# Ordering of the ScalarE sum-of-squares passes over their throw-away outputs, after the output projection and in the last normalisation

A Trainium2 kernel in raw Bass, reviewed for correctness before it was run.

## The reference

~~~python
import math
import jax
import jax.numpy as jnp
from jax import lax
import numpy as np
D_MODEL = 2048
BATCH = 1
SEQ = 256
DEPTH = 1
HEAD_DIM = 128
N_FOX_HEADS = 8
N_MOBA_HEADS = 8
FOX_WIDTH = N_FOX_HEADS * HEAD_DIM
MOBA_WIDTH = N_MOBA_HEADS * HEAD_DIM
MIX_WIDTH = FOX_WIDTH + MOBA_WIDTH
FOX_Q_BLOCK = 128
MOBA_BLOCK = 256
MOBA_TOPK = 3
MOBA_Q_CHUNK = 32
REL_BUCKETS = 32
REL_MAX_DIST = 128
N_GROUPS = 4
EXPERTS_PER_GROUP = 4
N_EXPERTS = N_GROUPS * EXPERTS_PER_GROUP
EXPERT_TOPK = 2
D_EXPERT = 512
EPS = 1e-6
NEG = -1e30
kernel_name = 'hymba_fox_moba_hmoe_layer'
def rmsnorm(x, g):
    xf = x.astype(jnp.float32)
    y = xf * lax.rsqrt(jnp.mean(xf * xf, axis=-1, keepdims=True) + EPS)
    return (y * g.astype(jnp.float32)).astype(x.dtype)
def rel_bucket(dist):
    max_exact = REL_BUCKETS // 2
    d = jnp.maximum(dist, 0)
    log_ratio = jnp.log(jnp.maximum(d, 1).astype(jnp.float32) / max_exact) / math.log(REL_MAX_DIST / max_exact)
    large = max_exact + (log_ratio * (REL_BUCKETS - max_exact)).astype(jnp.int32)
    large = jnp.minimum(large, REL_BUCKETS - 1)
    return jnp.where(d < max_exact, d, large)
def fox_attention(q, k, v, log_f):
    B, H, S, dh = q.shape
    c = jnp.cumsum(log_f, axis=-1)
    key_pos = jnp.arange(S)
    scale = dh ** -0.5
    def block(qb):
        start = qb * FOX_Q_BLOCK
        q_blk = lax.dynamic_slice_in_dim(q, start, FOX_Q_BLOCK, axis=2)
        c_blk = lax.dynamic_slice_in_dim(c, start, FOX_Q_BLOCK, axis=2)
        q_pos = start + jnp.arange(FOX_Q_BLOCK)
        s = jnp.einsum('bhqd,bhkd->bhqk', q_blk, k).astype(jnp.float32) * scale
        s = s + (c_blk[..., :, None] - c[..., None, :])
        s = jnp.where(key_pos[None, :] <= q_pos[:, None], s, NEG)
        p = jax.nn.softmax(s, axis=-1)
        return jnp.einsum('bhqk,bhkd->bhqd', p.astype(v.dtype), v)
    out = lax.map(block, jnp.arange(S // FOX_Q_BLOCK))
    return jnp.moveaxis(out, 0, 2).reshape(B, H, S, dh)
def moba_attention(q, k, v, rel_table):
    B, H, S, dh = q.shape
    nb = -(-S // MOBA_BLOCK)
    pad = nb * MOBA_BLOCK - S
    k_blocks = jnp.pad(k, ((0, 0), (0, 0), (0, pad), (0, 0))).reshape(B, H, nb, MOBA_BLOCK, dh)
    v_blocks = jnp.pad(v, ((0, 0), (0, 0), (0, pad), (0, 0))).reshape(B, H, nb, MOBA_BLOCK, dh)
    k_mean = jnp.mean(k_blocks, axis=3)
    n_sel = min(MOBA_TOPK, nb)
    scale = dh ** -0.5
    blk_off = jnp.arange(MOBA_BLOCK)
    b_ix = jnp.arange(B)[:, None, None, None]
    h_ix = jnp.arange(H)[None, :, None, None]
    def chunk(ci):
        start = ci * MOBA_Q_CHUNK
        own = start // MOBA_BLOCK
        q_c = lax.dynamic_slice_in_dim(q, start, MOBA_Q_CHUNK, axis=2)
        q_pos = start + jnp.arange(MOBA_Q_CHUNK)
        gate = jnp.einsum('bhqd,bhnd->bhqn', q_c, k_mean).astype(jnp.float32)
        gate = jnp.where(jnp.arange(nb) < own, gate, NEG)
        _, idx = lax.top_k(gate, n_sel)
        valid = idx < own
        k_sel = k_blocks[b_ix, h_ix, idx]
        v_sel = v_blocks[b_ix, h_ix, idx]
        k_own = lax.dynamic_index_in_dim(k_blocks, own, axis=2, keepdims=False)
        v_own = lax.dynamic_index_in_dim(v_blocks, own, axis=2, keepdims=False)
        pos_sel = idx[..., None] * MOBA_BLOCK + blk_off
        pos_own = own * MOBA_BLOCK + blk_off
        s_sel = jnp.einsum('bhqd,bhqkld->bhqkl', q_c, k_sel).astype(jnp.float32) * scale
        s_sel = s_sel + rel_table[h_ix[..., None], rel_bucket(q_pos[:, None, None] - pos_sel)].astype(jnp.float32)
        s_sel = jnp.where(valid[..., None], s_sel, NEG)
        s_own = jnp.einsum('bhqd,bhld->bhql', q_c, k_own).astype(jnp.float32) * scale
        s_own = s_own + rel_table[:, rel_bucket(q_pos[:, None] - pos_own[None, :])][None].astype(jnp.float32)
        s_own = jnp.where(pos_own[None, :] <= q_pos[:, None], s_own, NEG)
        s_all = jnp.concatenate([s_sel.reshape(B, H, MOBA_Q_CHUNK, n_sel * MOBA_BLOCK), s_own], axis=-1)
        p = jax.nn.softmax(s_all, axis=-1).astype(v.dtype)
        p_sel = p[..., :n_sel * MOBA_BLOCK].reshape(B, H, MOBA_Q_CHUNK, n_sel, MOBA_BLOCK)
        p_own = p[..., n_sel * MOBA_BLOCK:]
        return (jnp.einsum('bhqkl,bhqkld->bhqd', p_sel, v_sel)
                + jnp.einsum('bhql,bhld->bhqd', p_own, v_own))
    out = lax.map(chunk, jnp.arange(S // MOBA_Q_CHUNK))
    return jnp.moveaxis(out, 0, 2).reshape(B, H, S, dh)
def hier_moe(h, w_group_router, b_group_router, w_expert_router, b_expert_router, w_gate, w_up, w_down):
    B, S, D = h.shape
    t = h.reshape(B * S, D)
    g_logits = (t @ w_group_router).astype(jnp.float32) + b_group_router.astype(jnp.float32)
    p_group = jax.nn.softmax(g_logits, axis=-1)
    group = jnp.argmax(g_logits, axis=-1)
    p_top_group = jnp.take_along_axis(p_group, group[:, None], axis=-1)
    e_logits = jnp.einsum('td,dge->tge', t, w_expert_router).astype(jnp.float32) + b_expert_router.astype(jnp.float32)
    e_logits = jnp.take_along_axis(e_logits, group[:, None, None], axis=1)[:, 0]
    p_exp = jax.nn.softmax(e_logits, axis=-1)
    top_p, top_i = lax.top_k(p_exp, EXPERT_TOPK)
    top_p = top_p / jnp.sum(top_p, axis=-1, keepdims=True)
    within = jnp.sum(jax.nn.one_hot(top_i, EXPERTS_PER_GROUP, dtype=jnp.float32) * top_p[..., None], axis=1)
    combine = jax.nn.one_hot(group, N_GROUPS, dtype=jnp.float32)[:, :, None] * within[:, None, :] * p_top_group[:, :, None]
    combine = combine.reshape(-1, N_EXPERTS).astype(h.dtype)
    hid = jax.nn.silu(jnp.einsum('td,edf->tef', t, w_gate)) * jnp.einsum('td,edf->tef', t, w_up)
    y = jnp.einsum('tef,efd->td', hid * combine[:, :, None], w_down)
    return y.reshape(B, S, D)
def setup_inputs(seed: int = 0) -> dict:
    key = jax.random.key(seed)
    ks = jax.random.split(key, 20)
    f32 = jnp.float32
    L = DEPTH
    nrm = jax.random.normal
    x = nrm(ks[0], (BATCH, SEQ, D_MODEL), f32)
    attn_norm_g = 1.0 + 0.02 * nrm(ks[1], (L, D_MODEL), f32)
    w_qkv = nrm(ks[2], (L, D_MODEL, 3 * MIX_WIDTH), f32) * D_MODEL ** -0.5
    w_fg = nrm(ks[3], (L, D_MODEL, N_FOX_HEADS), f32) * (0.1 * D_MODEL ** -0.5)
    w_in = jnp.concatenate([w_qkv, w_fg], axis=-1)
    b_forget = 4.0 + 0.5 * nrm(ks[4], (L, N_FOX_HEADS), f32)
    fox_out_norm_g = 1.0 + 0.02 * nrm(ks[5], (L, FOX_WIDTH), f32)
    moba_out_norm_g = 1.0 + 0.02 * nrm(ks[6], (L, MOBA_WIDTH), f32)
    rel_bias = 0.5 * nrm(ks[7], (N_MOBA_HEADS, REL_BUCKETS), f32)
    w_out = nrm(ks[8], (L, MIX_WIDTH, D_MODEL), f32) * MIX_WIDTH ** -0.5
    ffn_norm_g = 1.0 + 0.02 * nrm(ks[9], (L, D_MODEL), f32)
    w_group_router = nrm(ks[10], (L, D_MODEL, N_GROUPS), f32) * D_MODEL ** -0.5
    b_group_router = 0.01 * nrm(ks[11], (L, N_GROUPS), f32)
    w_expert_router = nrm(ks[12], (L, D_MODEL, N_GROUPS, EXPERTS_PER_GROUP), f32) * D_MODEL ** -0.5
    b_expert_router = 0.01 * nrm(ks[13], (L, N_GROUPS, EXPERTS_PER_GROUP), f32)
    w_gate = nrm(ks[14], (L, N_EXPERTS, D_MODEL, D_EXPERT), f32) * D_MODEL ** -0.5
    w_up = nrm(ks[15], (L, N_EXPERTS, D_MODEL, D_EXPERT), f32) * D_MODEL ** -0.5
    w_down = nrm(ks[16], (L, N_EXPERTS, D_EXPERT, D_MODEL), f32) * D_EXPERT ** -0.5
    final_norm_g = 1.0 + 0.02 * nrm(ks[17], (D_MODEL,), f32)
    return {'x': x, 'attn_norm_g': attn_norm_g, 'w_in': w_in, 'b_forget': b_forget,
            'fox_out_norm_g': fox_out_norm_g, 'moba_out_norm_g': moba_out_norm_g, 'rel_bias': rel_bias,
            'w_out': w_out, 'ffn_norm_g': ffn_norm_g, 'w_group_router': w_group_router,
            'b_group_router': b_group_router, 'w_expert_router': w_expert_router,
            'b_expert_router': b_expert_router, 'w_gate': w_gate, 'w_up': w_up, 'w_down': w_down,
            'final_norm_g': final_norm_g}
def reference(x, attn_norm_g, w_in, b_forget, fox_out_norm_g, moba_out_norm_g, rel_bias, w_out, ffn_norm_g,
              w_group_router, b_group_router, w_expert_router, b_expert_router, w_gate, w_up, w_down,
              final_norm_g):
    B, S, _ = x.shape
    def to_heads(t, n):
        return t.reshape(B, S, n, HEAD_DIM).transpose(0, 2, 1, 3)
    def from_heads(t):
        return t.transpose(0, 2, 1, 3).reshape(B, S, -1)
    for l in range(DEPTH):
        h = rmsnorm(x, attn_norm_g[l])
        proj = h @ w_in[l]
        fox_qkv = proj[..., :3 * FOX_WIDTH]
        moba_qkv = proj[..., 3 * FOX_WIDTH:3 * MIX_WIDTH]
        f_logit = proj[..., 3 * MIX_WIDTH:]
        fq, fk, fv = [to_heads(t, N_FOX_HEADS) for t in jnp.split(fox_qkv, 3, axis=-1)]
        mq, mk, mv = [to_heads(t, N_MOBA_HEADS) for t in jnp.split(moba_qkv, 3, axis=-1)]
        log_f = jax.nn.log_sigmoid(f_logit.astype(jnp.float32) + b_forget[l].astype(jnp.float32)).transpose(0, 2, 1)
        fo = rmsnorm(from_heads(fox_attention(fq, fk, fv, log_f)), fox_out_norm_g[l])
        mo = rmsnorm(from_heads(moba_attention(mq, mk, mv, rel_bias)), moba_out_norm_g[l])
        x = x + jnp.concatenate([fo, mo], axis=-1) @ w_out[l]
        x = x + hier_moe(rmsnorm(x, ffn_norm_g[l]), w_group_router[l], b_group_router[l], w_expert_router[l],
                         b_expert_router[l], w_gate[l], w_up[l], w_down[l])
    return rmsnorm(x, final_norm_g)
_drawn_inputs = setup_inputs
def setup_inputs(seed=0):
    import zlib
    import numpy as np
    out = dict(_drawn_inputs(seed))
    spreads = {}
    factors = {'fox_out_norm_g': 11.647,
     'moba_out_norm_g': 11.44,
     'b_group_router': 27.175,
     'b_expert_router': 62.211,
     'final_norm_g': 7.968,
     'ffn_norm_g': 8.0}
    for name, (base, spread) in spreads.items():
        noise = np.random.default_rng([zlib.crc32(name.encode()), seed]).standard_normal(out[name].shape)
        drawn = base * np.exp(spread * noise) if base else spread * noise
        out[name] = jnp.asarray(drawn.astype(out[name].dtype))
    for name, factor in factors.items():
        out[name] = (out[name] * factor).astype(out[name].dtype)
    return out
~~~

## The kernel before

This version failed with a data race:

~~~text
RaceCondition: Single-core race (core 0)
WRITE(sqs) without proper synchronization with prior op WRITE(sqs) which is Activation instruction #236, but this WRITE is only synchronized with Activation instructions through #231.
Prior Instruction I-1419 : ACT Activation wait:S[x_added]>=1 out=[dt.float32@sqs_set:[[512, 128], [1, 512]], dt.float32@ssq_set+2:[[24, 128], [1, 1]]] in=[dt.float32@x_set:[[4096, 128], [1, 512]], 0, 1, 0] func=ActivationFunctionType.Square  update:S[squares]++1
Current Instruction I-1421 : ACT Activation wait:S[x_added]>=2 out=[dt.float32@sqs_set:[[512, 128], [1, 512]], dt.float32@ssq_set+6:[[24, 128], [1, 1]]] in=[dt.float32@x_set+2048:[[4096, 128], [1, 512]], 0, 1, 0] func=ActivationFunctionType.Square  update:S[squares]++1
~~~

Parts that the change does not touch are left out, as marked.

~~~python
from contextlib import ExitStack
import numpy as np
import concourse.bass as bass
from concourse import mybir
ALU = mybir.AluOpType
ACT = mybir.ActivationFunctionType
AX = mybir.AxisListType
F32 = mybir.dt.float32
F32R = mybir.dt.float32r
I32 = mybir.dt.int32
P = 128
T = 256
HALF = T // P
D = 2048
KD = D // P
HD = 128
HEADS = 16
FOX = 8
GROUP_H = 4
HEAD_GROUPS = HEADS // GROUP_H
NE = 16
F = 512
KF = F // P
CAP = 64
PAIRS = NE // 2
NG = 4
EG = NE // NG
EPS = 1e-6
NEG = -1e30
BUCKETS = 32
SCALE = HD ** -0.5
SLOT = 2048
RING = 6
MOE_RING = 16
EARLY = 6
KPS = SLOT // 512
FREE = 1
SLOTS_QKV = 3 * KD // KPS
SLOTS_IN = HEAD_GROUPS * SLOTS_QKV
SLOTS_OUT = (D // 512) * KD // KPS
SLOTS_PAIR = 2 * (2 * KD // KPS + KF * D // SLOT)
SLOTS_PASS = PAIRS * SLOTS_PAIR
N_HALVES = 2 * (SLOTS_IN + SLOTS_OUT)
SPLITS = 4
HALF_SLOT = SLOT // 2
assert SLOTS_QKV % RING == 0 and 2 * SLOTS_PAIR % MOE_RING == 0
COLS, C_N = {}, 0
# ... lines 48 to 52 left out
FIRST_COLS = COLS["onehot"].stop
NARROW = 96
def small_table(i):
# ... lines 56 to 64 left out
    put("window", np.tile(np.arange(CAP), (P, 1)))
    put("ramp", np.tile([4, 3, 2, 1], (P, 1)))
    put("steps", np.tile([CAP, 2 * CAP, 3 * CAP], (P, 1)))
# ... lines 68 to 73 left out
    put("bf", np.tile(i["b_forget"], (P, HALF)))
    put("rb", np.tile(np.concatenate([i["b_group_router"].reshape(-1), i["b_expert_router"].reshape(-1)]), (P, HALF)))
# ... lines 76 to 90 left out
def layer(nc, x_in, xT_in, small_in, w_in, w_out, w_gate, w_up, w_down, g_final, out):
    ctx = ExitStack()
    with ctx:
        def sem(name):
            return ctx.enter_context(nc.semaphore(name))
        start, attention = ExitStack(), ExitStack()
        def sb(name, shape, dt=F32, until=ctx):
            return until.enter_context(nc.sbuf_tensor(name, shape, dt))
# ... lines 99 to 109 left out
        gfin = sb("gfin", [P, D])
        sg = sb("sg", [P, F])
        hid = sb("hid", [P, F])
        hidT = sb("hidT", [P, KF, P])
        pickD = sb("pickD", [P, HALF, 2 * CAP])
        pickW = sb("pickW", [P, HALF, 2 * CAP])
        y_sum = sb("y_sum", [P, HALF, D])
        early_a = sb("early_a", [P, 4, SLOT])
        attention = ExitStack()
# ... lines 119 to 145 left out
        band_dram = nc.dram_tensor("band_dram", [HEADS, 384], F32)
        c_dram = nc.dram_tensor("c_dram", [HEADS, T], F32)
# ... lines 148 to 172 left out
        bank = [ctx.enter_context(nc.psum_tensor(f"bank{i}", [P, 512], F32)) for i in range(8)]
# ... lines 174 to 184 left out
        bias_ready = sem("bias_ready")
        squares = sem("squares")
        ms_ready, sd_ready = sem("ms_ready"), sem("sd_ready")
        small_pe, small_dve, small_act = sem("small_pe"), sem("small_dve"), sem("small_act")
# ... lines 189 to 209 left out
        gate_read, hid_ready = sem("gate_read"), sem("hid_ready")
        y_moved_act, y_moved_dve = sem("y_moved_act"), sem("y_moved_dve")
        out_ready, out_stored = sem("out_ready"), sem("out_stored")
        window_ready = sem("window_ready")
        dve_step, act_step = sem("dve_step"), sem("act_step")
        block = ctx.enter_context(nc.Block())
        w_in_v = w_in.rearrange("o (j k p) n -> (o p) j k n", p=P, k=KPS)
        w_out_v = w_out.rearrange("o (j k p) n -> (o p) j k n", p=P, k=KPS)
        w_gate_v = w_gate.rearrange("o e (j k p) f -> p (o e) j k f", p=P, k=KPS)
        w_up_v = w_up.rearrange("o e (j k p) f -> p (o e) j k f", p=P, k=KPS)
        w_down_v = w_down.rearrange("o e (k p) d -> p (o e) k d", p=P)
        gT_cols = COLS["gT"].start
        OUT_ORDER = [(kind, cb, 2 * kind + j) for kind in range(2) for cb in range(4) for j in range(2)]
        GATHER_BANKS = (6, 7, 4, 5)
        LAST_BANKS = (0, 1, 6, 7)
        LAST_ORDER = (0, 2, 1, 3)
        XT_BANK = {0: 4, 1: 6, 2: 0, 3: 2}
        OUT_BANKS = {(0, 0): 0, (0, 1): 2, (0, 2): 0, (0, 3): 2, (1, 0): 4, (1, 1): 6, (1, 2): 0, (1, 3): 2}
        def moe_slot(j):
            s = j % MOE_RING
            if s < EARLY:
                return early_a[:, s, :] if s < 4 else early_b[:, s - 4, :]
            s -= EARLY
            return ring[:, (SLOTS_IN + SLOTS_OUT + s) % RING, :] if s < RING else extra[:, s - RING, :]
        def tokens_of(cols):
            return cols.rearrange("p (k t) -> p k t", k=2)
        class Own:
            def __init__(self, eng, own):
                self.eng, self.own, self.n = eng, own, 0
            def __call__(self, ins):
                self.n += 1
                ins.then_inc(self.own, 1)
                self.eng.wait_ge(self.own, self.n)
        def half_block(n):
            s, part = divmod(n, 2)
            return s, s % RING, slice(part * HALF_SLOT, (part + 1) * HALF_SLOT)
        @block.sync
        def _(sp):
            def qkv_load(hg, s, first):
                b, j = divmod(s, KD // KPS)
                kind, half = divmod(hg, 2) if first else (hg // 2, hg % 2)
                col = kind * 3072 + half * 512 + b * 1024
                if not first or s >= RING:
                    sp.wait_ge(halves_split, 2 * (hg * SLOTS_QKV + s - RING + 1))
                sp.dma_start(ring[:, s % RING, :].rearrange("p (k n) -> p k n", k=KPS),
                             w_in_v[:, j, :, bass.ds(col, 512)]).then_inc(slot_in[s % RING], 16)
            sp.dma_start(small[:, 0:FIRST_COLS], small_in[:, 0:FIRST_COLS]).then_inc(first_loaded, 16)
            for c in range(4):
                sp.dma_start(xT[:, 4 * c:4 * c + 4, :], xT_in[:, 4 * c:4 * c + 4, :]).then_inc(xT_in_s[c], 16)
                if c < 3:
                    qkv_load(0, c, True)
                if c == 0:
                    sp.dma_start(small[:, FIRST_COLS:], small_in[:, FIRST_COLS:]).then_inc(small_loaded, 16)
            for s in range(3, SLOTS_QKV):
                qkv_load(0, s, True)
                if s == 4:
                    for h in range(HALF):
                        sp.dma_start(x[:, h, :], x_in[0, h * P:(h + 1) * P, :]).then_inc(x_loaded, 16)
            with sp.Fori(1, HEAD_GROUPS) as hg:
                for s in range(SLOTS_QKV):
                    qkv_load(hg, s, False)
            def moe_load(j, pair, j_in_pair):
                c, e = divmod(j_in_pair, 2)
                n = KD // KPS
                w, c = ((w_gate_v, c), (w_up_v, c - n), (w_down_v, c - 2 * n))[min(c // n, 2)]
                src = w[:, bass.ds(2 * pair + e, 1), c]
                dst = moe_slot(j)
                if w is w_down_v:
                    src = src.rearrange("p o d -> p (o d)")
                else:
                    dst, src = dst.rearrange("p (k f) -> p k f", k=KPS), src.rearrange("p o k f -> p (o k) f")
                sp.dma_start(dst, src).then_inc(moe_in[j % MOE_RING], 16)
            for i, (_, cb, j) in enumerate(OUT_ORDER):
                n = SLOTS_IN + i
                sp.wait_ge(halves_split, 2 * (n - RING + 1))
                sp.dma_start(ring[:, n % RING, :].rearrange("p (k n) -> p k n", k=KPS),
                             w_out_v[:, j, :, cb * 512:(cb + 1) * 512]).then_inc(slot_in[n % RING], 16)
                if i == 7:
                    sp.wait_ge(halves_used, 2 * SLOTS_IN)
                if i in (7, 9):
                    moe_load(i - 7, 0, i - 7)
                    moe_load(i - 6, 0, i - 6)
                if i == 12:
                    sp.wait_ge(pv_full, FREE + HEADS)
                    moe_load(4, 0, 4)
                    moe_load(5, 0, 5)
            def body_loads(body, base, first=False):
                for j in range(EARLY if first else 0, 2 * SLOTS_PAIR):
                    if not first or j >= MOE_RING:
                        sp.wait_ge(moe_used, base + (j - MOE_RING + 1))
                    elif j < EARLY + RING:
                        sp.wait_ge(halves_split, 2 * (SLOTS_IN + SLOTS_OUT - RING + 1 + j - EARLY))
                    else:
                        sp.wait_ge(halves_used, N_HALVES)
                    moe_load(j, 2 * body + j // SLOTS_PAIR, j % SLOTS_PAIR)
            body_loads(0, 0, True)
            with sp.Fori(1, PAIRS // 2) as body:
                body_loads(body, body * (2 * SLOTS_PAIR))
            sp.wait_ge(pass_ready, 1)
            passes = sp.value_load(n_pass[0:1, 0:1], min_val=1, max_val=T // CAP)
            with sp.If(passes > 1):
                with sp.Fori(1, passes) as p:
                    with sp.Fori(0, PAIRS // 2) as body:
                        body_loads(body, p * SLOTS_PASS + body * (2 * SLOTS_PAIR))
            for n in range(4):
                h, cols = n // 2, slice(n % 2 * (D // 2), (n % 2 + 1) * (D // 2))
                sp.wait_ge(out_ready, n + 1)
                sp.dma_start(out[0, h * P:(h + 1) * P, cols], x[:, h, cols]).then_inc(out_stored, 16)
            sp.wait_ge(out_stored, 16 * 4)
        @block.scalar
        def _(act):
            own = Own(act, act_step)
            for s in (exps_ready, gate_read, y_moved_act, t_moved):
                act.sem_inc(s, FREE)
            def root(k, cols=slice(0, 2)):
                act.wait_ge(ms_ready, k)
                nc.scalar.activation(sd[:, cols], ms[:, cols], ACT.Sqrt).then_inc(sd_ready, 1)
            def high(h, n):
                s, at, cols = half_block(n)
                done = 2 * SLOTS_QKV * h + n
                act.wait_ge(slot_in[at], 16 * (SLOTS_QKV // RING * h + s // RING + 1))
                if not (isinstance(h, int) and done < SPLITS):
                    act.wait_ge(halves_used, done - SPLITS + 1)
                nc.scalar.activation(w_hi[:, n % SPLITS, :], ring[:, at, cols], ACT.Copy).then_inc(halves_hi, 1)
            act.wait_ge(first_loaded, 16)
            for k in range(KD):
                if k % 4 == 0:
                    act.wait_ge(xT_in_s[k // 4], 16)
                nc.scalar.activation(hT_hi[:, k, :], xT[:, k, :], ACT.Copy,
                                     scale=gT[:, k:k + 1]).then_inc(hT_hi_ready, 1)
                if k == 3:
                    high(0, 0)
                if k == 7:
                    high(0, 1)
            high(0, 2)
            high(0, 3)
            def attend(h, s):
                g = h - 1
                def turned(a):
                    act.wait_ge(t_full, FREE + 4 * g + a + 1)
                    act.wait_ge(pv_full, FREE + 4 * g + a)
                    nc.scalar.activation(prT[:, :], bank[7][:, 0:3 * P], ACT.Copy).then_inc(t_moved, 1)
                def exps(a):
                    act.wait_ge(nmx_ready, 4 * g + a + 1)
                    act.wait_ge(t_full, FREE + 4 * g + a)
                    for qt, (lo, hi) in enumerate(((0, P), (P, 3 * P))):
                        last = nc.scalar.activation(pr[:, lo:hi], sc[:, lo:hi], ACT.Exp, bias=nmx[:, qt:qt + 1],
                                                    accum_out=rsum[:, qt:qt + 1])
                    last.then_inc(exps_ready, 1)
                def outputs(a):
                    n = 4 * g + a
                    act.wait_ge(pv_full, FREE + n + 1)
                    act.wait_ge(sq_added, 1 + n)
                    src = bank[4 + a % 2][:, 0:T]
                    nc.scalar.activation(oT_hi[:, bass.ds(n, 1), :].rearrange("p o t -> p (o t)"), src, ACT.Copy,
                                         scale=small[:, bass.ds(gT_cols + KD + n, 1)])
                    nc.scalar.activation(sq[:, :], src, ACT.Square).then_inc(o_hi_ready, 1)
                if 1 <= s <= 4:
                    turned(s - 1)
                if s < 4:
                    exps(s)
                if 2 <= s < 6:
                    outputs(s - 2)
            def period(h, s, attending):
                high(h, 2 * s + 4)
                if attending:
                    attend(h, s)
                high(h, 2 * s + 5)
                if s == SLOTS_QKV - 1:
                    act.wait_ge(halves_used, 2 * SLOTS_QKV * h + 2 * s + 2)
                    if attending:
                        act.wait_ge(pv_full, FREE + 4 * h)
                    for half in range(HALF):
                        nc.scalar.activation(v_tok[:, half, :], bank[4 + half][:, :], ACT.Copy,
                                             scale=rs[:, 0, half:half + 1]).then_inc(v_moved, 1)
            for s in range(SLOTS_QKV):
                if s == 4:
                    act.wait_ge(x_loaded, 16 * HALF)
                    for h in range(HALF):
                        nc.scalar.activation((heads, rows)[h][:, :], x[:, h, :], ACT.Square,
                                             accum_out=ssq[:, h:h + 1]).then_inc(squares, 1)
                    root(1)
                if s == SLOTS_QKV - 1:
                    act.wait_ge(small_dve, 2)
                period(0, s, False)
                if s == 6:
                    act.wait_ge(small_dve, 3)
                    own(nc.scalar.activation(zf[:, 3, :], zf[:, 2, :], ACT.Exp, scale=-1.0))
                    nc.scalar.activation(zf[:, 2, :], zf[:, 3, :], ACT.Ln, bias=1.0).then_inc(small_act, 1)
            with act.Fori(1, HEAD_GROUPS) as h:
                for s in range(SLOTS_QKV):
                    period(h, s, True)
            def new_x(cb):
                for h in range(HALF):
                    act.wait_ge(x_added, 2 * cb + h + 1)
                    part = slice(cb * 512, (cb + 1) * 512)
                    nc.scalar.activation(sqs[:, :, :].rearrange("p o t -> p (o t)"), x[:, h, part], ACT.Square,
                                         accum_out=ssq[:, 2 + 4 * h + cb:3 + 4 * h + cb]).then_inc(squares, 1)
            def new_xT(cb):
                act.wait_ge(xt_full, 2 * cb + 1)
                nc.scalar.activation(newT[:, 4 * cb:4 * cb + 2, :], tokens_of(bank[XT_BANK[cb]][:, :]),
                                     ACT.Copy).then_inc(xt_moved_act, 1)
            for i in range(SLOTS_OUT):
                if i in (12, 14):
                    new_xT(i // 2 - 6)
                if 2 * i + 4 < 2 * SLOTS_OUT:
                    high(HEAD_GROUPS, 2 * i + 4)
                if i < 6:
                    attend(HEAD_GROUPS, i)
                if 2 * i + 5 < 2 * SLOTS_OUT:
                    high(HEAD_GROUPS, 2 * i + 5)
                if i == 1:
                    root(2)
                if i == 8:
                    root(3)
                if i in (11, 13, 15):
                    new_x(i // 2 - 5)
            new_xT(2)
            new_x(3)
            new_xT(3)
            root(4)
            act.wait_ge(small_dve, 7)
            nc.scalar.activation(less[:, :, :], less[:, :, :], ACT.Exp).then_inc(small_act, 1)
            act.wait_ge(pass_ready, 1)
            act.dma_start(gfin[:, :], g_final.partition_broadcast(P)).then_inc(gfin_loaded, 16)
            for h in range(HALF):
                nc.scalar.activation(y_sum[:, h, :], x[:, h, :], ACT.Copy).then_inc(y_begun, 1)
            passes = act.value_load(n_pass[0:1, 0:1], min_val=1, max_val=T // CAP)
            with act.Fori(0, passes) as p:
                with act.Fori(0, PAIRS) as i:
                    q = p * PAIRS + i
                    base = q * SLOTS_PAIR
                    act.wait_ge(moe_used, base + 8)
                    act.wait_ge(hid_ready, FREE + q)
                    nc.scalar.activation(sg[:, :], bank[0][:, :], ACT.Silu).then_inc(gate_read, 1)
                    act.wait_ge(hidT_full, q + 1)
                    nc.scalar.activation(hidT[:, :, :].rearrange("p k s -> p (k s)"), bank[6][:, :],
                                         ACT.Copy).then_inc(hidT_moved, 1)
                    act.wait_ge(moe_used, base + SLOTS_PAIR)
                    for cb in range(2):
                        nc.scalar.activation(y_slots[:, cb * 512:(cb + 1) * 512], bank[2 + cb][:, :],
                                             ACT.Copy).then_inc(y_moved_act, 1)
            nc.scalar.activation(sd[:, :], ms[:, :], ACT.Sqrt).then_inc(sd_ready, 1)
            for n in range(8):
                h, cb = divmod(n, 4)
                cb = LAST_ORDER[cb]
                act.wait_ge(scat_moved, passes * (8 * PAIRS) + n + 1)
                nc.scalar.activation(sg[:, :], y_sum[:, h, cb * 512:(cb + 1) * 512], ACT.Square,
                                     accum_out=ssq[:, 12 + n:13 + n]).then_inc(squares, 1)
                if n == 5:
                    root(5, slice(0, 1))
            root(6, slice(1, 2))
        @block.gpsimd
        def _(pool):
            nc.gpsimd.memset(lf[:, :, FOX:], 0.0).then_inc(lf_zero, 1)
            nc.gpsimd.memset(sqs[:, :, :], 0.0).then_inc(sq_added, 1)
            pool.wait_ge(first_loaded, 16)
            pool.wait_ge(small_loaded, 16)
            for w, n, gains in ((wf, FOX, gT[:, 0:KD]), (wr, NG + NE, gT[:, 2 * KD:3 * KD])):
                by_block = w[:, 0:KD * n].rearrange("p (k n) -> p k n", k=KD)
                nc.gpsimd.tensor_tensor(by_block, by_block, gains.unsqueeze(2).to_broadcast([P, KD, n]),
                                        ALU.mult).then_inc(wsmall_ready, 1)
            pool.wait_ge(small_dve, 1)
            pool.dma_start(band_dram.ap(), band).then_inc(band_stored, 16)
            pool.wait_ge(band_stored, 16)
            band_v = bass.AP(tensor=band_dram, offset=0, ap=[[1, P], [384, HEADS], [1, T]])
            c_v = bass.AP(tensor=c_dram, offset=0, ap=[[0, P], [T, HEADS], [1, T]])
            pool.dma_start(windows[:, :, :], band_v[:, 0:GROUP_H, :]).then_inc(bias_loaded, 16)
            pool.wait_ge(small_dve, 5)
            pool.dma_start(c_dram.ap(), crow[:, :]).then_inc(c_stored, 16)
            pool.wait_ge(c_stored, 16)
            pool.dma_start(c_keys[:, :, :], c_v[:, 0:GROUP_H, :]).then_inc(bias_loaded, 16)
            def group_bias(g):
                pool.wait_ge(bias_loaded, 32 * (g + 1))
                if g:
                    pool.wait_ge(s_moved, FREE + 4 * g)
                for lo, hi in ((0, P), (P, 3 * P)):
                    last = nc.gpsimd.tensor_tensor(bias[:, :, lo:hi], windows[:, :, 0:hi - lo][:, :, ::-1],
                                                   c_keys[:, :, 0:hi - lo], ALU.add)
                last.then_inc(bias_ready, 1)
                if g < HEAD_GROUPS - 1:
                    pool.wait_ge(bias_ready, g + 1)
                    cols = slice(GROUP_H * (g + 1), GROUP_H * (g + 2))
                    pool.dma_start(windows[:, :, :], band_v[:, cols, :]).then_inc(bias_loaded, 16)
                    pool.dma_start(c_keys[:, :, :], c_v[:, cols, :]).then_inc(bias_loaded, 16)
            group_bias(0)
            for n in range(HEADS):
                pool.wait_ge(o_hi_ready, n + 1)
                pool.wait_ge(sq_added, 1 + n)
                dst = sqs[:, n // FOX, :]
                nc.gpsimd.tensor_tensor(dst, dst, sq[:, :], ALU.add).then_inc(sq_added, 1)
                if n % GROUP_H == GROUP_H - 1 and n < HEADS - 1:
                    group_bias(n // GROUP_H + 1)
            nc.gpsimd.memset(pickWT[:, :], 0.0)
            pool.wait_ge(routed_pe, 1)
            nc.gpsimd.memset(y_slots, 0.0).then_inc(y_zero, 1)
        @block.vector
        def _(dve):
            own = Own(dve, dve_step)
            for s in (s_moved, y_moved_dve, hid_ready, pr_ready, o_moved):
                dve.sem_inc(s, FREE)
            def rsqrt(k, sums, width, row=None, cols=slice(0, 2), beside=None):
                nc.vector.tensor_scalar(ms[:, cols], sums, 1.0 / width, EPS, ALU.mult, ALU.add).then_inc(ms_ready, 1)
                if beside:
                    beside()
                dve.wait_ge(ms_ready, k)
                dve.wait_ge(sd_ready, k + (k > 4))
                guess, error = r0[:, cols], r1[:, cols]
                own(nc.vector.reciprocal(guess, sd[:, cols]))
                own(nc.vector.tensor_tensor(error, guess, guess, ALU.mult))
                own(nc.vector.tensor_tensor(error, error, ms[:, cols], ALU.mult))
                own(nc.vector.tensor_scalar(error, error, -0.5, 1.5, ALU.mult, ALU.add))
                own(nc.vector.tensor_tensor(rs[:, k - 1 if row is None else row, cols], guess, error, ALU.mult))
            def low(h, n):
                s, at, cols = half_block(n)
                done = 2 * SLOTS_QKV * h + n
                dve.wait_ge(halves_hi, done + 1)
                ins = nc.vector.tensor_tensor(w_lo[:, n % SPLITS, :], ring[:, at, cols],
                                              w_hi[:, n % SPLITS, :].bitcast(F32), ALU.subtract)
                ins.then_inc(halves_split, 1)
            dve.wait_ge(small_pe, 1)
            nc.vector.tensor_copy(band, bank[7][0:HEADS, 0:384]).then_inc(small_dve, 1)
            for k in range(KD):
                dve.wait_ge(hT_hi_ready, k + 1)
                nc.vector.scalar_tensor_tensor(out=hT_lo[:, k, :], in0=xT[:, k, :], scalar=gT[:, k:k + 1],
                                               in1=hT_hi[:, k, :].bitcast(F32), op0=ALU.mult,
                                               op1=ALU.subtract).then_inc(hT_ready, 1)
                if k == 3:
                    low(0, 0)
                if k == 7:
                    low(0, 1)
            low(0, 2)
            low(0, 3)
            def attend(h, s, part):
                g = h - 1
                def scores(a):
                    dve.wait_ge(s_full, 4 * g + a + 1)
                    if a == 0:
                        dve.wait_ge(bias_ready, g + 1)
                    dve.wait_ge(exps_ready, FREE + 4 * g + a)
                    for qt, (lo, hi) in enumerate(((0, P), (P, 3 * P))):
                        last = nc.vector.scalar_tensor_tensor(
                            out=sc[:, lo:hi], in0=bank[6][:, lo:hi], scalar=cneg[:, qt, bass.ds(4 * g + a, 1)],
                            in1=bias[:, a, lo:hi], op0=ALU.subtract, op1=ALU.add)
                    last.then_inc(s_moved, 1)
                    dve.wait_ge(s_moved, FREE + 4 * g + a + 1)
                    for qt, (lo, hi) in enumerate(((0, P), (P, 3 * P))):
                        last = nc.vector.tensor_reduce(nmx[:, qt:qt + 1], sc[:, lo:hi], AX.X, ALU.max, negate=True)
                    last.then_inc(nmx_ready, 1)
                def probs(a):
                    dve.wait_ge(exps_ready, FREE + 4 * g + a + 1)
                    nc.vector.reciprocal(rinv[:, :], rsum[:, :]).then_inc(pr_ready, 1)
                    dve.wait_ge(pr_ready, FREE + 2 * (4 * g + a) + 1)
                    for qt, (lo, hi) in enumerate(((0, P), (P, 3 * P))):
                        last = nc.vector.tensor_scalar(pr[:, lo:hi], pr[:, lo:hi], rinv[:, qt:qt + 1], None, ALU.mult)
                    last.then_inc(pr_ready, 1)
                def outputs(a):
                    n = 4 * g + a
                    dve.wait_ge(o_hi_ready, n + 1)
                    nc.vector.scalar_tensor_tensor(
                        out=oT_lo[:, bass.ds(n, 1), :].rearrange("p o t -> p (o t)"), in0=bank[4 + a % 2][:, 0:T],
                        scalar=small[:, bass.ds(gT_cols + KD + n, 1)],
                        in1=oT_hi[:, bass.ds(n, 1), :].rearrange("p o t -> p (o t)").bitcast(F32), op0=ALU.mult,
                        op1=ALU.subtract).then_inc(o_moved, 1)
                if part == 0 and s < 4:
                    scores(s)
                if part == 1 and s < 4:
                    probs(s)
                if part == 2 and 2 <= s < 6:
                    outputs(s - 2)
            def by_head(h, s, dst, first_bank, scale, moved):
                dve.wait_ge(halves_used, 2 * SLOTS_QKV * h + 2 * s)
                for n in range(2):
                    nc.vector.tensor_tensor(dst[:, 2 * n:2 * n + 2, :], tokens_of(bank[first_bank + n][:, :]),
                                            scale[:, :].unsqueeze(1).to_broadcast([P, 2, T]),
                                            ALU.mult).then_inc(moved, 1)
            def period(h, s, attending):
                if attending:
                    attend(h, s, 0)
                low(h, 2 * s + 4)
                if attending:
                    attend(h, s, 1)
                low(h, 2 * s + 5)
                if attending:
                    attend(h, s, 2)
                if s == 7:
                    if attending:
                        dve.wait_ge(s_full, 4 * h)
                    by_head(h, 4, qT, 0, rsq_rows, q_moved)
                if s == 9:
                    by_head(h, 8, kT, 2, rs_rows, k_moved)
            for s in range(SLOTS_QKV):
                if s == 4:
                    dve.wait_ge(squares, HALF)
                    rsqrt(1, ssq[:, 0:2], D)
                    for half in range(HALF):
                        last = nc.vector.tensor_scalar(pr[:, half * P:(half + 1) * P], ident,
                                                       rs[:, 0, half:half + 1], None, ALU.mult)
                    last.then_inc(small_dve, 1)
                if s == 6:
                    dve.wait_ge(small_pe, 3)
                    nc.vector.tensor_copy(rs_rows[:, :], bank[7][:, 0:T])
                    own(nc.vector.tensor_scalar(rsq_rows[:, :], bank[7][:, 0:T], SCALE, None, ALU.mult))
                period(0, s, False)
                if s == 5:
                    dve.wait_ge(small_pe, 2)
                    zb, neg, mag, ln1 = zf[:, 0, :], zf[:, 1, :], zf[:, 2, :], zf[:, 2, :]
                    for half in range(HALF):
                        cols = slice(half * FOX, (half + 1) * FOX)
                        own(nc.vector.scalar_tensor_tensor(
                            out=zb[:, cols], in0=bank[6][:, half * NARROW:half * NARROW + FOX],
                            scalar=rs[:, 0, half:half + 1], in1=of("bf")[:, cols], op0=ALU.mult, op1=ALU.add))
                    own(nc.vector.tensor_scalar(neg, zb, 0.0, None, ALU.min))
                    nc.vector.scalar_tensor_tensor(out=mag, in0=neg, scalar=-2.0, in1=zb, op0=ALU.mult,
                                                   op1=ALU.add).then_inc(small_dve, 1)
                if s == 7:
                    dve.wait_ge(small_act, 1)
                    dve.wait_ge(lf_zero, 1)
                    by_half = [v.rearrange("p (h n) -> p h n", h=HALF) for v in (neg, ln1)]
                    nc.vector.tensor_tensor(lf[:, :, 0:FOX], by_half[1], by_half[0], ALU.subtract).then_inc(small_dve, 1)
                if s == 9:
                    dve.wait_ge(small_pe, 4)
                    nc.vector.tensor_copy(crow[:, :], bank[6][0:HEADS, 0:T])
                    nc.vector.tensor_copy(cneg[:, :, :], bank[6][:, T:T + HALF * HEADS].rearrange(
                        "p (h n) -> p h n", h=HALF)).then_inc(small_dve, 1)
            with dve.Fori(1, HEAD_GROUPS) as h:
                for s in range(SLOTS_QKV):
                    period(h, s, True)
            def add_out(kind, cb):
                i = OUT_ORDER.index((kind, cb, 2 * kind + 1))
                dve.wait_ge(halves_used, 2 * (SLOTS_IN + i + 1))
                for h in range(HALF):
                    part = x[:, h, cb * 512:(cb + 1) * 512]
                    ins = nc.vector.scalar_tensor_tensor(
                        out=part, in0=bank[OUT_BANKS[kind, cb] + h][:, :], scalar=rs[:, 1 + kind, h:h + 1], in1=part,
                        op0=ALU.mult, op1=ALU.add)
                    ins.then_inc(x_added if kind else fox_added, 1)
            def new_xT(cb):
                dve.wait_ge(xt_full, 2 * cb + 2)
                nc.vector.tensor_copy(newT[:, 4 * cb + 2:4 * cb + 4, :],
                                      tokens_of(bank[XT_BANK[cb] + 1][:, :])).then_inc(xt_moved_dve, 1)
            for i in range(SLOTS_OUT):
                if i in (12, 14):
# ... lines 653 to 673 left out
            new_xT(3)
            dve.wait_ge(squares, HALF + 8)
            own(nc.vector.tensor_reduce(ssq[:, 10:12], ssq[:, 2:10].rearrange("p (h c) -> p h c", h=HALF),
                                        AX.X, ALU.add))
            rsqrt(4, ssq[:, 10:12], D)
            TT, TR = nc.vector.tensor_tensor, nc.vector.tensor_reduce
# ... lines 680 to 743 left out
            with dve.Fori(0, passes) as p:
                with dve.Fori(0, PAIRS) as i:
# ... lines 746 to 765 left out
                    for n in range(8):
                        cb, h = divmod(n, HALF)
                        dve.wait_ge(scat_full, 8 * q + n + 1)
                        part = y_sum[:, h, cb * 512:(cb + 1) * 512]
                        nc.vector.tensor_tensor(part, part, bank[7 - n % 2][:, :], ALU.add).then_inc(scat_moved, 1)
                    dve.wait_ge(wt_full, FREE + q + 1)
                    nc.vector.tensor_copy(pickWT[:, :], bank[2][:, 0:T]).then_inc(wt_moved, 1)
                    dve.wait_ge(gate_read, FREE + q + 1)
                    dve.wait_ge(moe_used, base + 16)
                    nc.vector.tensor_tensor(hid[:, :], sg[:, :], bank[1][:, :], ALU.mult).then_inc(hid_ready, 1)
                    dve.wait_ge(moe_used, base + SLOTS_PAIR)
                    for cb in range(2, 4):
# ... lines 778 to 781 left out
            def add_last(n):
                h, cb = n // 4, LAST_ORDER[n % 4]
                dve.wait_ge(scat_full, passes * (8 * PAIRS) + n + 1)
                part = y_sum[:, h, cb * 512:(cb + 1) * 512]
                nc.vector.tensor_tensor(part, part, bank[LAST_BANKS[n % 4]][:, :], ALU.add).then_inc(scat_moved, 1)
            def total(h):
                dve.wait_ge(squares, HALF + 8 + 4 * (h + 1))
                own(nc.vector.tensor_reduce(ssq[:, 20 + h:21 + h], ssq[:, 12 + 4 * h:16 + 4 * h], AX.X, ALU.add))
            def finish(h):
                for part in range(2):
                    cols = slice(part * (D // 2), (part + 1) * (D // 2))
                    nc.vector.scalar_tensor_tensor(out=x[:, h, cols], in0=y_sum[:, h, cols], scalar=rs[:, 4, h:h + 1],
                                                   in1=gfin[:, cols], op0=ALU.mult, op1=ALU.mult).then_inc(out_ready, 1)
            for n in range(6):
# ... lines 796 to 805 left out
        def _(pe):
# ... lines 807 to 980 left out
            def pair(body, u):
# ... lines 982 to 1027 left out
                for k in range(KF):
                    last = nc.tensor.transpose(bank[6][:, k * P:(k + 1) * P], hid[:, k * P:(k + 1) * P], ident)
                last.then_inc(hidT_full, 1)
                pe.wait_ge(hidT_moved, q + 1)
# ... lines 1032 to 1055 left out
def kernel(**inputs):
# ... lines 1057 to 1068 left out
    args = [nc.dram_tensor(n, a.shape, mybir.dt.from_np(a.dtype), kind="ExternalInput").ap()
            for n, a in arrays.items()]
    args.append(nc.dram_tensor("out", i["x"].shape, F32, kind="ExternalOutput").ap())
# ... lines 1072 to 1075 left out
~~~

## The change

The sums of squares for the FFN norm and the final norm come from ScalarE `Square` activations whose `accum_out` column is the result and whose full-width output is scratch. The change makes each write of the shared scratch `sqs` wait, through `squares`, for the write before it. In the tail it alternates the scratch between `sg` and `hid`, and each write waits for the one two steps earlier, so that neighbouring squares can still overlap.

~~~diff
--- before.py
+++ after.py
@@ -401,8 +401,9 @@
                     period(h, s, True)
             def new_x(cb):
                 for h in range(HALF):
                     act.wait_ge(x_added, 2 * cb + h + 1)
+                    act.wait_ge(squares, HALF + 2 * cb + h)
                     part = slice(cb * 512, (cb + 1) * 512)
                     nc.scalar.activation(sqs[:, :, :].rearrange("p o t -> p (o t)"), x[:, h, part], ACT.Square,
                                          accum_out=ssq[:, 2 + 4 * h + cb:3 + 4 * h + cb]).then_inc(squares, 1)
             def new_xT(cb):
@@ -453,9 +454,11 @@
             for n in range(8):
                 h, cb = divmod(n, 4)
                 cb = LAST_ORDER[cb]
                 act.wait_ge(scat_moved, passes * (8 * PAIRS) + n + 1)
-                nc.scalar.activation(sg[:, :], y_sum[:, h, cb * 512:(cb + 1) * 512], ACT.Square,
+                if n >= 2:
+                    act.wait_ge(squares, HALF + 8 + n - 1)
+                nc.scalar.activation((sg, hid)[n % 2][:, :], y_sum[:, h, cb * 512:(cb + 1) * 512], ACT.Square,
                                      accum_out=ssq[:, 12 + n:13 + n]).then_inc(squares, 1)
                 if n == 5:
                     root(5, slice(0, 1))
             root(6, slice(1, 2))
~~~

## The check

The check is the build for the chip, then a run in the instruction-level simulator with its race detector on. The run must end, and the outputs must be finite and agree with the reference within bounds. The ways it can end:

A. it passes
B. a data race: two accesses to the same memory (SBUF, PSUM or DRAM) that nothing orders, a PSUM bank conflict among them
C. a semaphore race: a wait that different increments can meet, or an increment or clear that is not ordered with a wait and can change what the wait sees
D. deadlock or hang: instructions wait on each other for ever, whether the build finds the cycle, the simulator stops, or the run times out
E. NaN or inf turns up in an output or on the way
F. wrong values: finite, but they differ from the reference by more than the check allows
G. a read of memory that was never written or still holds another tile's data, or an access out of bounds
H. the build refuses the kernel: no space, an operand or instruction that the hardware rules do not allow, or a check of the builder such as low-precision accumulation
I. the chip stops the program with an error

## The review, before the run

**`sqs` in `new_x`.** The reported race was ScalarE overwriting its own scratch with nothing ordering the two writes. `squares` is raised only by ScalarE: two at `s == 4`, eight in `new_x`, eight in the tail. Before step (cb, h) the earlier increments total 2 + 2cb + h. The new line `act.wait_ge(squares, HALF + 2 * cb + h)` asks for exactly that, so all earlier squares have landed. With cb=0, h=1 it waits for 3, the increment of the instruction named in the report. With cb=3, h=1 it waits for 9, and the total becomes 10. Each wait is met by instructions already issued on the same queue, so it cannot block for ever.

**Earlier users of `sqs`.** GpSimd accumulates into it, and the attention norms are taken from those sums. The first `new_x` write passed the detector in the earlier run; the report is against the second write. `x_added` comes after `rs` for the second norm, so the sums are already consumed.

**`ssq` columns.** `2 + 4 * h + cb` covers 2..9, and VectorE reduces `ssq[:, 2:10]` after `squares >= HALF + 8` = 10. The tail uses 12..19 and the totals use 20 and 21. All fit the row of 24 and do not overlap.

**Tail scratch, self-overwrite.** Step n writes `(sg, hid)[n % 2]`, last written at n-2. That write brings `squares` to 10 + (n-2) + 1 = 9 + n. The wait `HALF + 8 + n - 1` is also 9 + n. For n=2 it is 11 (n=0 done), and for n=7 it is 16 (n=5 done). This is exact.

**`sg` at n=0.** The last Silu write was followed by VectorE's `hid` multiply. The wait on `scat_moved` for `add_last(0)` is satisfied by VectorE after that multiply, which itself waited on `gate_read`. Both hazards are closed.

**`hid` at n=1, the new user.** VectorE's last write precedes `add_last` in its queue. The PE transposes read `hid`, and ScalarE waited for `hidT_full` at `q + 1` in the last trip; the final scatters also come later on PE. Shape is [P, 512] float32, equal to the `y_sum` slice. `hid` is allocated until `ctx`, so no later tile takes its memory.

**`sd` and `ms`.** The extra full-width Sqrt after the loop is `sd_ready` 5, matched by `k + (k > 4)`: 6 for root 5 and 7 for root 6. VectorE rewrites `ms` only after `total(0)` saw `squares >= 14`, which is after that Sqrt on ScalarE. Root 5 then inherits the order through `ms_ready`.

**Consumers of `squares`.** VectorE waits at 2, 10, 14 and 18. No count changed, only waits were added, and there is a single incrementing engine, so no wait can be met by the wrong increment.

**Deadlock.** By its own wait, `add_last(n)` does not depend on the square of step n-2 or later, and `total(0)` needs only n ≤ 3. Root 5 follows n=5, when VectorE has issued six adds.

**Numerics.** The scratch contents are never read again; the accumulators are unchanged.

**Least trust: the lifetime of `sqs`.** Its allocation is in lines left out. If its memory were handed to `extra`, whose loads wait only for `halves_used >= N_HALVES`, or to `newT`, then the writes in `new_x(2)` and `new_x(3)` could collide. The visible waits fit another layout: `early_a` is exactly the size of the two `hT` tensors, and `extra` is exactly the size of the two `oT` tensors, which become free at that point. The second weak place is the MoE section, which the failing run never reached; the waits that can be seen there hold.

Chances: A 64, B 22, C 2, D 3, E 1, F 5, G 1, H 1, I 1.

Forecast: A

## The result

The version passed the check.

## Why

**The reported race.** The report's first write fills `ssq_set+2` and its second fills `ssq_set+6`. By `ssq[:, 2 + 4 * h + cb:3 + 4 * h + cb]` these are cb = 0 with h = 0 and h = 1. Both write all of `sqs`. The only wait was on `x_added`, which VectorE raises and which says nothing about ScalarE's previous square. The report says the second write is ordered only through Activation #231, while the first is #236. Issue order on one queue did not count as synchronisation.

**The new wait in `new_x`.** Two squares raise `squares` at `s == 4`, and h is the inner loop of `new_x`. So 2 + 2·cb + h increments precede step (cb, h) in code. `act.wait_ge(squares, HALF + 2 * cb + h)` asks for all of them: 2, 3, 4, and so on up to 9.
- One less leaves the newest write unordered by this wait; at h = 1 that is the old race.
- One more stops the run. The wait stands first in the ScalarE queue and the square that would raise the count stands behind it.
- Counting by the accumulator column, 4·h + cb, would also hang. Step (0, 1) would wait for 6 with 3 ever posted.

**The same pattern in the tail.** The old loop wrote `sg` eight times with `scat_moved` before each and no wait on `squares`; before step 6 `root(5)` also waits on `ms_ready`, for which the visible VectorE code needs only steps 0 to 3. Both are raised by VectorE, which had not waited for the square just before, so they left the same gap. The earlier run stopped before reaching it, so a report there is not run. A repair of `new_x` alone would have left this gap.

The new code alternates `(sg, hid)[n % 2]`. Step n needs step n-2 finished, which makes 10 + (n-1) = 9 + n increments. `HALF + 8 + n - 1` is the same number. With one less the wait would cover no step later than n-3, and step n-2 would be left open to a race unless something else orders it. Keeping `sg` alone with this wait would race too, since step n-1 would still be open. The guard `if n >= 2` only saves two waits, because 9 and 10 are already reached before steps 0 and 1.

**`hid` as a new scratch.** Its last reader is the transpose group ended by `last.then_inc(hidT_full, 1)`. ScalarE passed `act.wait_ge(hidT_full, q + 1)` in the last trip. Its last writer is VectorE's multiply, which `add_last` follows on VectorE before it raises `scat_moved`, for which ScalarE waits. Both are closed before step 1. A scratch whose last reader was not ordered before ScalarE, directly or through another engine, would have needed a wait of its own.

**`sg` at step 0.** VectorE's last read is the multiply into `hid`. `add_last(0)` follows it on VectorE and raises `scat_moved`, for which ScalarE waits.

**Values and counts.** Only the accumulator columns are used afterwards. Columns 2..9 and 12..19 are unchanged, and no increment was added, so VectorE's `squares` thresholds keep their meaning.

**Not settled.** The pass does not show that each added wait is needed by itself. It covers only the number of `passes` that the input gave. The allocation of `sqs` and the VectorE lines around `add_last` are among the lines left out, so their safety rests on the pass. Whether alternating two buffers saves time is not run.

## On a chip

The added orders are semaphore waits, so by the code they do not depend on the simulator's timing. The Trainium skill, in "ScalarE: Activation LUTs", says `Sqrt` comes from a table with a loose error budget and should be checked, and the kernel refines the reciprocal with one correction step. Nothing shown measures the final outputs on a chip.

## The review in hindsight

The forecast was right. The deciding step was to count `squares` before each write: 2 + 2cb + h in `new_x`, and "brings `squares` to 10 + (n-2) + 1 = 9 + n" in the tail, each equal to the wait. It then treated `hid` as a new user and found its last reader and writer, which is where a change of scratch buffer could have opened a second race.

Using the old report as evidence for the first `sqs` write was also sound, since the report names the second one.

One step was thinner than it reads. "`add_last(n)` does not depend on the square of step n-2 or later" is visible inside `add_last`, but the order in which VectorE calls `add_last`, `total` and the last norm lies in the lines left out, as do the PE scatters. The pass closed those places; the visible code did not.

The 22 for a data race fits the two doubts that the review names: memory sharing of `sqs`, and the later section that the failing run never reached. With those lines left out and no earlier run past that point shown, that doubt was reasonable.

## What to carry to other kernels

A scratch output that nobody reads is still a write: two of them on an engine such as ScalarE into the same bytes need a wait or an explicit drain between them, and a wait on another engine's progress need not supply that order. When a race of this kind is repaired, look for the same pattern further on, because the failing run stopped at the first one. For a wait on the engine's own counter, count the increments that precede it in code: with k buffers in rotation, step n must wait for step n-k, one less leaves that step's write open unless something else orders it, and more than has been issued hangs. Before borrowing another buffer as scratch, find its last reader and writer and the wait that covers both.
